# A change to a kernel

A Trainium2 kernel in raw Bass. Each change is traced through the code before it is run; then its result is given, and at the end why.

## The inputs

From the reference program:

~~~python
D_MODEL = 1024
BATCH = 1
SEQ = 512
DEPTH = 1
CTX_LEN = 256
GRID_W = 64
HEAD_DIM = 64
BRANCH_WIDTH = 512
N_BRANCH = 3
A_HEADS = 8
A_KV_HEADS = 2
WINDOW = 128
B_HEADS = 8
B_KV_HEADS = 2
C_HEADS = 4
C_DK = 128
C_DV = 128
CHUNK = 64
BLOCK = 128
D_FF = 2816
CONV_W = 3
ROPE_THETA = 10000.0
AXIS_ROPE_DIM = HEAD_DIM // 2
N_MOD = 6
EPS = 1e-6
NEG_BIG = -1e30
PROJ_SIZES = (A_HEADS * HEAD_DIM, A_KV_HEADS * HEAD_DIM, A_KV_HEADS * HEAD_DIM,
              B_HEADS * HEAD_DIM, B_KV_HEADS * HEAD_DIM, B_KV_HEADS * HEAD_DIM,
              C_HEADS * C_DK, C_HEADS * C_DK, C_HEADS * C_DK, C_HEADS * C_DV, C_HEADS * C_DV,
              N_BRANCH * D_MODEL)
PROJ_WIDTH = sum(PROJ_SIZES)
DEPTH_2 = 2
N_MEM = 256
ROPE_THETA_2 = 500000.0
Q_BLOCK = 128
MLA_HEADS = 8
MLA_NOPE = 64
MLA_ROPE = 32
MLA_V = 64
MLA_Q_LORA = 384
MLA_KV_LORA = 256
SGU_GROUPS = 4
SGU_GROUP_DIM = 64
SGU_WIDTH = SGU_GROUPS * SGU_GROUP_DIM
SGU_CHUNK = 128
DIFF_HEADS = 4
DIFF_QK_DIM = 32
def setup_inputs(seed=0):
    out = dict(first_inputs(seed))
    for name, value in second_inputs(seed + 1).items():
        if name != "x":
            out[name + "_2"] = value
    return out
def setup_inputs(seed=0):
    import zlib
    import numpy as np
    out = dict(_drawn_inputs(seed))
    spreads = {}
    factors = {'norm_mix': 4.802,
     'sink_a': 8.0,
     'qn_b': 8.0,
     'kn_b': 8.0,
     'gn_c': 6.491,
     'b_dw': 4.158,
     'mla_cq_g_2': 8.0,
     'mla_ckv_g_2': 4.38,
     'diff_lam_k1_2': 4.438,
     'diff_lam_k2_2': 3.819,
     'ffn_conv_b_2': 5.833,
     'sgu_norm_g_2': 3.589,
     'sgu_b_s_2': 3.56,
     'diff_sub_g_2': 2.933}
    for name, (base, spread) in spreads.items():
        noise = np.random.default_rng([zlib.crc32(name.encode()), seed]).standard_normal(out[name].shape)
        drawn = base * np.exp(spread * noise) if base else spread * noise
        out[name] = jnp.asarray(drawn.astype(out[name].dtype))
    for name, factor in factors.items():
        out[name] = (out[name] * factor).astype(out[name].dtype)
    return out
~~~

## The kernel

This version passes the check below. Parts that the changes do not touch are left out, as marked.

~~~python
from contextlib import ExitStack
import numpy as np
import concourse.bass as bass
from concourse import mybir
F32 = mybir.dt.float32
F32R = mybir.dt.float32r
I32 = mybir.dt.int32
ALU = mybir.AluOpType
ACT = mybir.ActivationFunctionType
AX = mybir.AxisListType
P = 128
D = 1024
KT = D // P
T = 512
TB = T // P
CT = 256
CB = CT // P
ALLT = CT + T
FF = 2816
FT = FF // P
HD = 64
# ... lines 22 to 31 left out
C_HEADS = 4
SLAB = 16
RING = 4
# ... lines 35 to 37 left out
SQUARES = 4
# ... lines 39 to 72 left out
B2_AT = {}
# ... lines 74 to 77 left out
    B2_AT[_name] = _at
# ... lines 79 to 92 left out
    at, places = 0, {}
# ... lines 94 to 110 left out
def build_program(nc, stream, xT_in, ctxT_in, memT_in, pos_in, const_in, axial_in, par1_in, par2_in, out):
    stack = ExitStack()
    with stack:
# ... lines 114 to 123 left out
        def same_place(name, of, shape, dt, at=0):
            return nc.alloc_sbuf_tensor_at(own_name(name), shape, dt, offset=place[of] + at)
# ... lines 126 to 144 left out
        xT = sb("xT", [P, KT, T])
        hT = sb("hT", [P, KT, T])
        h_lo = same_place("h_lo", "hT", [P, KT, T], F32R)
        h_hi = sb("h_hi", [P, KT, T], F32R)
# ... lines 149 to 160 left out
        class Signal:
            def __init__(self, role, count, shares=None):
                role = shares or role
                if role not in roles:
                    roles[role] = stack.enter_context(nc.semaphore(role))
                self.sem, self.start = roles[role], used_here.get(role, 0)
                used_here[role] = self.start + count
            def at(self, n):
                return n + self.start
# ... lines 170 to 212 left out
            def round_to(self, act, slab, last):
                while self.rounded <= min(slab, last - 1):
                    self.round(act, self.rounded)
                    self.rounded += 1
            def round_second(self, act, slab):
                if self.rounded == slab and slab < self.limit:
                    self.round(act, slab, free=True)
                    self.rounded += 1
# ... lines 221 to 224 left out
            def halve_to(self, dve, slab, last):
                while self.halved <= min(slab, last - 1):
                    self.halve(dve, self.halved)
                    self.halved += 1
# ... lines 229 to 297 left out
        ws = Stream()
        ws.limit, ws.rounded, ws.halved = RING_SLABS, WHOLE_SLABS, WHOLE_SLABS
        def stage(name, tensor=None, scalar=None, vector=None, gpsimd=None, sync=None):
# ... lines 301 to 324 left out
        def keep_busy(pe, times, b):
            for _ in range(times):
                nc.tensor.matmul(bank[:, b, 0:P], con("ident"), con("ident"), start=True, stop=True)
        class Split:
            def __init__(self, hi, lo, whole=None):
                self.whole, self.hi, self.lo, self.ready, self.waited, self.base, self.by_turns = whole, hi, lo, None, 0, 0, None
# ... lines 331 to 426 left out
                return tiles[0][2]["at"] // SLAB
# ... lines 428 to 476 left out
            def gpsimd(pool):
                if norm:
                    norm.gpsimd(pool)
                if pool_also:
                    pool_also(pool)
# ... lines 482 to 486 left out
        def weights_still(at, kts, x, cols=slice(None), first=0):
# ... lines 488 to 618 left out
            def gpsimd(self, pool):
                for k in range(1, 2 * self.halved, 2):
                    j = self.jobs[0]
                    pool.wait_ge(self.upper_ready.sem, self.upper_ready.at(k + 1))
                    nc.gpsimd.tensor_tensor(j["end"][2](k), j["out"](k), j["end"][1](k).bitcast(F32), ALU.subtract)\
                        .then_inc(self.lower_by_pool.sem, 1)
                for n, j in enumerate(self.jobs):
                    if j["end"] and j["end"][0] == "times":
                        for k in range(j["tiles"]):
                            pool.wait_ge(self.normed.sem, self.normed.at(self.starts[n] + k + 1))
                            nc.gpsimd.tensor_tensor(j["out"](k), j["end"][1](k), j["src"](k), ALU.mult)
# ... lines 630 to 670 left out
            def sum(self, pe, n):
                if n == KT - 2:
                    pe.wait_ge(self.first_out.sem, self.first_out.at(1))
                    pe.wait_ge(self.squares_added.sem, self.squares_added.at(KT - 2))
                    nc.tensor.matmul(bank[:, 0, :], con("ones"), self.square_place(0), start=True, stop=False)
                if n == KT - 1:
                    pe.wait_ge(self.square_ready.sem, self.square_ready.at(KT))
                    nc.tensor.matmul(bank[:, 0, :], con("ones"), self.square_place(KT - 1), start=False, stop=True)\
                        .then_inc(self.square_summed.sem, 1)
# ... lines 680 to 693 left out
            def next_rms(self, act):
                if self.to is not None:
                    return
                act.wait_ge(self.next_square_summed.sem, self.next_square_summed.at(KT))
                root_of_mean(act, self.next_scale, bank[:, 1, :]).then_inc(self.next_scale_ready.sem, 1)
# ... lines 699 to 709 left out
            def next_squares(self, act):
                if self.to is not None:
                    return
                for n in range(KT):
                    self.wait_added(act, n)
                    if n >= SQUARES:
                        act.wait_ge(self.next_square_summed.sem, self.next_square_summed.at(n - SQUARES + 1))
                    nc.scalar.activation(self.squares[:, n % SQUARES, :], xT[:, n, :], ACT.Square)\
                        .then_inc(self.next_square_ready.sem, 1)
            def read_first(self, dve):
                dve.wait_ge(self.square_ready.sem, self.square_ready.at(1))
                nc.vector.tensor_copy(self.raw[:, 0, :], bank[:, 0, :]).then_inc(self.first_out.sem, 1)
# ... lines 722 to 734 left out
            def gpsimd(self, pool):
                for n in self.pool_tiles:
                    pool.wait_ge(self.normed.sem, self.normed.at(n + 1))
                    nc.gpsimd.tensor_tensor(xT[:, n, :], xT[:, n, :], self.raw[:, n, :], ALU.add)\
                        .then_inc(self.added_by_pool.sem, 1)
# ... lines 740 to 749 left out
            def vector(dve):
                for n, (raw, _, cos, sin, _) in enumerate(jobs):
                    if n >= 2:
                        dve.wait_ge(roped.sem, roped.at(n - 1))
                    nc.vector.tensor_tensor(work[:, n % 2, :], raw, cos, ALU.mult)
                    dve.wait_ge(rotated.sem, rotated.at(n + 1))
                    nc.vector.tensor_tensor(work[:, 2 + n % 2, :], bank[:, n % 4, :], sin, ALU.mult)\
                        .then_inc(by_sin.sem, 1)
            def gpsimd(pool):
                for n in range(n_jobs):
                    pool.wait_ge(by_sin.sem, by_sin.at(n + 1))
                    nc.gpsimd.tensor_tensor(jobs[n][4], work[:, n % 2, :], work[:, 2 + n % 2, :], ALU.add)\
                        .then_inc(roped.sem, 1)
# ... lines 763 to 909 left out
            def gpsimd(pool):
                for u in range(N):
                    pool.wait_ge(inverse_ready.sem, inverse_ready.at(u + 1))
                    p = probs[:, u % 2, 0:MEM]
                    nc.gpsimd.tensor_tensor(p, p, stat[:, u % 2, 2, 0:1].to_broadcast([P, MEM]), ALU.mult).then_inc(probs_ready.sem, 1)
            stage(name, tensor=tensor, scalar=scalar, vector=vector, gpsimd=gpsimd)
        class Beside:
            def __init__(self, tiles, upto, turns, rounds, table=None, spare=None):
                self.tiles, self.upto, self.turns, self.rounds = tiles, upto, turns, rounds
                self.table, self.spare = table, spare
                self.blocks, self.read = 0, 0
                self.tile_done = Signal("tile_done", len(tiles))
                self.tile_read = Signal("out_by_act", len(tiles))
                self.turned = Signal("rotated", len(turns))
                self.by_sin = Signal("by_sin", len(turns))
# ... lines 925 to 932 left out
                    last = ws.mm(pe, self.tiles[m]["at"] + k, 1, bank[:, 7, :], (h_hi[:, k, :], h_lo[:, k, :]), True, k == 0, k == KT - 1)
# ... lines 934 to 941 left out
            def scalar(self, act, u):
                while self.read < self.upto[u] // KT:
                    tile = self.tiles[self.read]
                    act.wait_ge(self.tile_done.sem, self.tile_done.at(self.read + 1))
                    nc.scalar.activation(tile["out"], bank[:, 7, :], ACT.Copy, scale=tile["scale"]).then_inc(self.tile_read.sem, 1)
                    self.read += 1
                if u in self.rounds:
                    ws.round_to(act, self.rounds[u], ws.limit)
            def sines(self, dve, u):
                if u in self.turns:
                    m = self.turns.index(u)
                    dve.wait_ge(self.turned.sem, self.turned.at(m + 1))
                    nc.vector.tensor_tensor(self.spare, bank[:, 7, :], self.table[:, 1, :], ALU.mult).then_inc(self.by_sin.sem, 1)
            def vector(self, dve, u):
                if u - 1 in self.turns:
                    out = self.tiles[self.turns.index(u - 1)]["out"]
                    nc.vector.tensor_tensor(out, out, self.table[:, 0, :], ALU.mult)
                    dve.drain()
                    nc.vector.tensor_tensor(out, out, self.spare, ALU.add)
                if u in self.rounds:
                    ws.halve_to(dve, self.rounds[u], ws.limit)
        def paired_attention(name, pairs, unit_of, read_out, work, beside, sink=None):
# ... lines 964 to 983 left out
            def tensor(pe):
# ... lines 985 to 992 left out
                def transposes(u, b):
# ... lines 994 to 1008 left out
                    last.then_inc(turned[b].sem, 1)
# ... lines 1010 to 1038 left out
            def scalar(act):
                def exps(u):
                    w = units[u]["width"]
                    if u >= 2:
                        b = len(groups(u - 2)) - 1
                        act.wait_ge(turned[b].sem, turned[b].at(thirds[u - 1] if b == 2 else u - 1))
# ... lines 1045 to 1052 left out
                for u in range(N):
                    if u + 1 < N:
                        exps(u + 1)
                    _, first, end = groups(u)[1]
                    act.wait_ge(turned[1].sem, turned[1].at(u + 1))
# ... lines 1058 to 1060 left out
            def vector(dve):
# ... lines 1062 to 1075 left out
                def copy(u, b):
                    if b < len(groups(u)):
                        _, first, end = groups(u)[b]
                        dve.wait_ge(turned[b].sem, turned[b].at(thirds[u + 1] if b == 2 else u + 1))
                        nc.vector.tensor_copy(probsT[:, u % 2, first * P:end * P], bank[:, 4, 0:(end - first) * P]).then_inc(probs_out[b].sem, 1)
# ... lines 1081 to 1102 left out
            def gpsimd(pool):
                for u in range(N):
                    pool.wait_ge(inverse_ready.sem, inverse_ready.at(u + 1))
                    for g in range(2):
                        p = probs[:, u % 2, g, 0:units[u]["keys"] * P]
                        nc.gpsimd.tensor_tensor(p, p, stat[:, u % 2, 2, g:g + 1].to_broadcast([P, p.shape[1]]), ALU.mult)\
                            .then_inc(probs_ready.sem, 1)
            stage(name, tensor=tensor, scalar=scalar, vector=vector, gpsimd=gpsimd)
        def two_attentions(name, latent, dq, dk, dv, read_latent, read_diff, work, neg_lam):
# ... lines 1112 to 1119 left out
            turned = [Signal(f"turned{g}", N) for g in range(2)]
# ... lines 1121 to 1135 left out
            def tensor(pe):
# ... lines 1137 to 1150 left out
                def transposes(u):
                    for g in range(2):
# ... lines 1153 to 1160 left out
                        last.then_inc(turned[g].sem, 1)
# ... lines 1162 to 1203 left out
            def scalar(act):
                def exps(u):
                    for g in range(2):
                        act.wait_ge(max_ready.sem, max_ready.at(2 * u + g + 1))
                        if u >= 2:
                            act.wait_ge(turned[g].sem, turned[g].at(u - 1))
# ... lines 1210 to 1219 left out
                def copy(u):
                    act.wait_ge(turned[0].sem, turned[0].at(u + 1))
# ... lines 1222 to 1234 left out
            def vector(dve):
# ... lines 1236 to 1256 left out
                def copy(u):
                    dve.wait_ge(turned[1].sem, turned[1].at(u + 1))
# ... lines 1259 to 1284 left out
            def gpsimd(pool):
                for u in range(N):
                    pool.wait_ge(inverse_ready.sem, inverse_ready.at(u + 1))
                    for g in range(2):
                        p = probs[:, u % 2, g, :]
# ... lines 1290 to 1296 stand in the diff
            center_ready = Signal("center_ready", FT)
# ... lines 1298 to 1304 stand in the diff
                for n in range(FT):
                    if n == rest and between:
                        between()
                    if split:
                        split(eng, first_slab + n + SLABS_AHEAD, ws.limit)
                    body(n, n)
            places = x.hi.shape[1]
            rounded = Signal("operand_rounded", FT)
            split = Signal("operand_split", FT)
            used = Signal("operand_used", FT)
            sum_done = post.sum_done if post else Signal("tile_done", KT)
            def down(pe):
# ... lines 1317 to 1322 left out
                pe.wait_ge(split.sem, split.at(EARLY))
# ... lines 1324 to 1333 left out
                for k in range(EARLY, FT - 2):
                    pe.wait_ge(split.sem, split.at(k + 1))
                    for n in range(KT):
                        product(k, n)
                pe.wait_ge(split.sem, split.at(FT))
# ... lines 1339 to 1348 left out
            def tensor(pe):
                def products(n, j):
                    out_ap = pair(j)
                    pe.wait_ge(slab_split, ws.count(first_slab, n) - WHOLE_SLABS)
# ... lines 1353 to 1362 left out
                    last.then_inc(pair_done.sem, 1)
                def two_pairs():
                    ws.first_two(pe, first_slab)
                    pe.wait_ge(banks_free.sem, banks_free.at(2))
                    def part_of(n, k):
# ... lines 1368 to 1373 left out
                        if k == KT - 1 and n % 2:
                            last.then_inc(pair_done.sem, 1)
# ... lines 1376 to 1381 left out
                    for n in range(4):
                        for k in range(TOGETHER, KT):
# ... lines 1384 to 1393 stand in the diff
            def scalar(act):
                def upper(k):
                    act.wait_ge(gated_ready.sem, gated_ready.at(k + 3))
                    if k < EARLY:
                        out = early[:, k, :]
# ... lines 1399 to 1402 left out
                    nc.scalar.activation(out, x.whole[:, k, :], ACT.Copy).then_inc(rounded.sem, 1)
                def first_uppers():
# ... lines 1405 to 1411 stand in the diff
                        col = n + s * FT
                        last = nc.scalar.activation(work[:, j % 2, s, :], out_ap[s], ACT.Identity,
                                                    bias=conv_b(col), scale=conv_w(2 * FT + col))
                    last.then_inc(center_ready.sem, 1)
                    act.wait_ge(banks_free.sem, banks_free.at(n + (1 + per_turn)))
                    s = 0 if on_first else 1
                    nc.scalar.activation(work[:, j % 2, s, :], work[:, j % 2, s, :], func).then_inc(acted.sem, 1)
# ... lines 1419 to 1426 stand in the diff
                    if EARLY <= k + 2 < FT:
                        upper(k + 2)
                    ws.round_to(act, (at_down + k * KT) // SLAB + SLABS_AHEAD, ws.limit)
                outs(act, "act")
                if post:
# ... lines 1432 to 1434 left out
                    ws.round_second(act, (at_down + FT * KT) // SLAB + 1)
                    if not post.left:
                        post.next_squares(act)
                        post.next_rms(act)
            def vector(dve):
                nc.vector.memset(small[:, 255:256], 0.0).then_inc(banks_free.sem, per_turn)
                def lower(k):
                    dve.wait_ge(rounded.sem, rounded.at(k + 1))
                    hi = early[:, k, :] if k < EARLY else x.hi[:, k % places, :]
                    nc.vector.tensor_tensor(x.lo[:, k, :], x.whole[:, k, :], hi.bitcast(F32), ALU.subtract).then_inc(split.sem, 1)
                def first_lowers():
                    for k in range(EARLY):
                        lower(k)
                def taps(n, j):
                    dve.wait_ge(center_ready.sem, center_ready.at(n + 1))
                    out_ap = pair(j)
                    for lo, tap in ((1, 0), (0, 2)):
                        for s in range(2):
                            col = n + (s * FT + tap * 2 * FT)
                            w = work[:, j % 2, s, lo:lo + T - 1]
                            last = nc.vector.scalar_tensor_tensor(w, out_ap[s][:, 1 - lo:T - lo], conv_w(col), w,
                                                                  ALU.mult, ALU.add)
# ... lines 1457 to 1466 stand in the diff
                    ws.halve_to(dve, (at_down + k * KT) // SLAB + SLABS_AHEAD, ws.limit)
                outs(dve, "dve")
                if post:
                    if not post.left:
                        post.read_first(dve)
                    for n in range(KT):
                        post.add_square(dve, n)
                    if post.left:
                        ws.halve_to(dve, (at_down + FT * KT) // SLAB + 1, ws.limit)
                    else:
                        post.vector(dve, (at_down + FT * KT) // SLAB + 1)
            def gpsimd(pool):
                def gate(n, j):
# ... lines 1480 to 1486 stand in the diff
                    post.gpsimd(pool)
            def outs(eng, which):
                for n, (engine, read_out) in enumerate(read_outs):
                    if engine == which:
                        eng.wait_ge(sum_done.sem, sum_done.at(n + 1))
                        read_out(eng, bank[:, n, :])
            def feed(sp):
                if sync:
                    ws.feed(sp, first_slab + FT + RING - 1)
# ... lines 1496 to 1501 left out
        def project(name, at, x, post):
            rounded = Signal("operand_rounded", KT)
            x.ready = Signal("operand_split", KT)
            def tensor(pe):
                keep_busy(pe, 12, 7)
                for n in range(KT):
# ... lines 1508 to 1510 left out
                    if n >= 2:
# ... lines 1512 to 1518 stand in the diff
                    nc.scalar.activation(x.hi[:, k, :], x.whole[:, k, :], ACT.Copy).then_inc(rounded.sem, 1)
                for n in range(KT):
# ... lines 1521 to 1529 stand in the diff
                    dve.wait_ge(rounded.sem, rounded.at(k + 1))
                    nc.vector.tensor_tensor(x.lo[:, k, :], x.whole[:, k, :], x.hi[:, k, :].bitcast(F32), ALU.subtract)\
# ... lines 1532 to 1542 stand in the diff
            first_k, first_v, first_q = at_k // SLAB, at_v // SLAB, AT_QUERY // SLAB
            AHEAD = (4, 5, 6, 7, 0, 1, 2, 3)
# ... lines 1545 to 1547 left out
            mem_squares = hT[:, 0:4, :].rearrange("p k (e n) -> p (k e) n", e=2)
            mem_scale = hT[:, 4, 0:MEM]
            rounded = Signal("operand_rounded", KT)
            x.ready = Signal("operand_split", KT)
# ... lines 1552 to 1568 left out
            def tensor(pe):
# ... lines 1570 to 1590 left out
                def next_sums(which):
                    for n in which:
                        if n == 0:
                            pe.wait_ge(post.scale_ready.sem, post.scale_ready.at(1))
                        pe.wait_ge(post.next_square_ready.sem, post.next_square_ready.at(n + 1))
                        nc.tensor.matmul(bank[:, 0, :], con("ones"), post.squares[:, n % SQUARES, :], start=n == 0, stop=n == KT - 1)\
                            .then_inc(post.next_square_summed.sem, 1)
# ... lines 1598 to 1654 left out
            def scalar(act):
                def leave(n):
                    nc.scalar.activation(post.raw[:, n, :], bank[:, n, :], ACT.Copy).then_inc(y_left.sem, 1)
# ... lines 1658 to 1664 left out
                def next_squares(which):
                    for n in which:
                        act.wait_ge(added.sem, added.at(n + 1))
                        if n >= SQUARES:
                            act.wait_ge(post.next_square_summed.sem, post.next_square_summed.at(n - SQUARES + 1))
                        nc.scalar.activation(post.squares[:, n % SQUARES, :], xT[:, AHEAD[n], :], ACT.Square)\
                            .then_inc(post.next_square_ready.sem, 1)
                def round_h(which):
                    for k in which:
                        act.wait_ge(h_normed.sem, h_normed.at(k + 1))
                        nc.scalar.activation(h_hi[:, k, :], hT[:, k, :], ACT.Copy).then_inc(h_rounded.sem, 1)
# ... lines 1676 to 1682 left out
                for g in range(2):
                    nc.scalar.activation(post.squares[:, 2 + g, :], x.whole[:, REST + g, :], ACT.Square).then_inc(sub_squared.sem, 1)
# ... lines 1685 to 1736 left out
            def vector(dve):
                def new_x(n):
# ... lines 1739 to 1743 left out
                    nc.vector.tensor_tensor(xT[:, t, :], xT[:, t, :], post.raw[:, t, :], ALU.add).then_inc(added.sem, 1)
# ... lines 1745 to 1752 left out
                def lower(k):
                    dve.wait_ge(rounded.sem, rounded.at(k + 1))
                    nc.vector.tensor_tensor(x.lo[:, k, :], x.whole[:, k, :], x.hi[:, k, :].bitcast(F32), ALU.subtract)\
                        .then_inc(x.ready.sem, 1)
# ... lines 1757 to 1785 left out
                dve.wait_ge(post.scale_ready.sem, post.scale_ready.at(1))
# ... lines 1787 to 1806 left out
        def scan_branch(keys, gates, q, v, y, work):
# ... lines 1808 to 1829 left out
            def split(ap, m):
# ... lines 1831 to 2187 left out
        with ExitStack() as s:
# ... lines 2189 to 2280 left out
            norm = Norms([
                dict(src=lambda k: xT[:, k, :], tiles=KT, cols=T, ones=con("ones"), inv=1.0 / D,
                     gain=lambda k: gain_x[:, k, 0:1], out=lambda k: hT[:, k, :],
                     end=("split", split_hi, split_lo, lambda k: mod[:, k, 0:1])),
                dict(src=lambda k: ctxT[:, k, :], tiles=KT, cols=CT, ones=con("ones"), inv=1.0 / D,
                     gain=lambda k: gain_x[:, k, 1:2], out=lambda k: hcT[:, k, :],
                     end=("split", lambda k: hc_hi[:, k, :], lambda k: hc_lo[:, k, :], lambda k: mod[:, k, 1:2]))],
                squares, x_scales, load_context, loaded=(1, ctx_in), splits=[(h, 0), (hc, KT)], given=True)
# ... lines 2289 to 2310 left out
        def load_x(sp):
            sp.dma_start(axial[:, :, :], axial_in).then_inc(axial_loaded.sem, 16)
            ws.feed(sp, FRONT + 5)
            sp.dma_start(xT[:, :, :], xT_in).then_inc(x_again.sem, 16)
        with ExitStack() as here:
# ... lines 2316 to 2318 left out
            with ExitStack() as f:
                cg = same_place("cg", "gates", [P, C_HEADS, T], F32)
                work = same_place("ropeB", "gates", [P, 2, T], F32, C_HEADS * T * 4)
                squares = tmp("squaresB", [P, 6, T], f)
# ... lines 2323 to 2374 left out
                turns = [(kA[:, CT:ALLT], 4)] + [(qkB[:, n, :], None) for n in range(4)] + [(kB[:, CT:ALLT], None)]
# ... lines 2376 to 2439 left out
        with ExitStack() as here:
# ... lines 2441 to 2539 left out
            def angles(dve, n):
                two_pi = 2 * np.pi
                parts, left = [], two_pi
# ... lines 2543 to 2571 left out
            merged_parts = Split(h_hi, same_place("merged_lo", "merged", [P, KT, T], F32R), merged)
            linear("out", [("dve", T, weights_still(B1_AT["out"] + n * KT, KT, merged_parts), residual(n)) for n in range(KT)],
                   banks=7, operands=[merged_parts], sync=load_positions,
# ... lines 2575 to 2592 stand in the diff
            squares = tmp("squaresF", [P, SQUARES, T], here)
            scales = tmp("scalesF", [P, 2, T], here)
            up_down("1", B1_AT, ACT.Silu, False, col(par1, PAR1["conv_w"]), col(par1, PAR1["conv_b"]),
                    lambda h: Norms([dict(src=lambda k: xT[:, k, :], tiles=KT, cols=T, ones=con("ones"), inv=1.0 / D,
                                          gain=lambda k: gain_f[:, k:k + 1], out=lambda k: hT[:, k, :],
                                          end=("split", split_hi, split_lo, lambda k: mod[:, 3 * KT + k, 0:1]))],
                                    squares, scales, splits=[(h, 0)]),
                    lambda n: ("dve", lambda dve, ps: nc.vector.scalar_tensor_tensor(
                        xT[:, n, :], ps, mod[:, 5 * KT + n, 0:1], xT[:, n, :], ALU.mult, ALU.add)))
# ... lines 2602 to 2607 left out
        mix = tmp("mix", [P, KT, T], phase)
        mix_lo = same_place("mix_lo", "mix", [P, KT, T], F32R)
        raw = tmp("raw", [P, KT, T], phase)
        squares2 = tmp("squares2", [P, SQUARES, T], phase)
        scales2 = tmp("scales2", [P, 2, T], phase)
        def p2(name, n=1, at=0):
            return par2[:, PAR2[name] + at:PAR2[name] + at + n]
        def one_norm(name, src, gain, out, tiles=KT, cols=T, ones="ones", width=D, end=None):
            return dict(src=src, tiles=tiles, cols=cols, ones=con(ones), inv=1.0 / width, gain=gain, out=out, end=end)
        class Lead:
            def __init__(self, gain, squares, scales, post=None, final_gain=None, at_end=None):
                self.gain, self.squares, self.post, self.final_gain, self.at_end = gain, squares, post, final_gain, at_end
                self.scale, self.first_scale = scales[:, 0, :], squares(0, 1)
                self.sums = 1 if post else 2
                self.normed = Signal("normed", KT if post else 0)
                self.added = Signal("added_by_dve", KT if post else 0)
                self.upper_ready = Signal("upper_ready", KT)
                self.lower_ready = Signal("lower_ready", KT)
                self.square_ready = Signal("square_ready", self.sums * KT)
                self.squares_added = Signal("squares_added", self.sums)
                self.square_summed = Signal("square_summed", 1)
                self.first_root = Signal("next_scale_ready", 1 if final_gain else 0)
                self.product_ready = Signal("sum_read", 1 if final_gain else 0)
                self.root_ready = Signal("scaled", 1 if final_gain else 0)
                self.scale_ready = Signal("scale_ready", 1)
                self.turned = Signal("rotated", 1)
                self.column_ready = Signal("sum_read_by_act", 1)
            def scalar(self, act):
                for k in range(KT):
                    if self.post:
                        act.wait_ge(self.added.sem, self.added.at(k + 1))
                    nc.scalar.activation(h_hi[:, k, :], xT[:, k, :], ACT.Identity, scale=self.gain(k)).then_inc(self.upper_ready.sem, 1)
                    nc.scalar.activation(self.squares(0, k), xT[:, k, :], ACT.Square).then_inc(self.square_ready.sem, 1)
                    if self.final_gain:
                        nc.scalar.activation(self.squares(1, k), xT[:, k, :], ACT.Square, scale=self.final_gain(k))\
                            .then_inc(self.square_ready.sem, 1)
            def vector(self, dve, halves):
# ... lines 2645 to 2651 left out
                def add(k):
                    dve.wait_ge(self.normed.sem, self.normed.at(k + 1))
                    nc.vector.tensor_tensor(xT[:, k, :], xT[:, k, :], post.raw[:, k, :], ALU.add).then_inc(self.added.sem, 1)
                def lower(k):
                    dve.wait_ge(self.upper_ready.sem, self.upper_ready.at(k + 1))
                    nc.vector.scalar_tensor_tensor(h_lo[:, k, :], xT[:, k, :], self.gain(k), h_hi[:, k, :].bitcast(F32),
                                                   ALU.mult, ALU.subtract).then_inc(self.lower_ready.sem, 1)
                def total(k):
                    for m in range(self.sums):
                        dve.wait_ge(self.square_ready.sem, self.square_ready.at(self.sums * k + m + 1))
# ... lines 2662 to 2686 left out
                if self.final_gain:
# ... lines 2688 to 2692 left out
                    nc.vector.tensor_tensor(self.scale, self.scale, self.first_scale, ALU.mult).then_inc(self.scale_ready.sem, 1)
                halves[1]()
                dve.wait_ge(self.scale_ready.sem, self.scale_ready.at(1))
            def sum(self, pe):
                for m in range(self.sums):
                    pe.wait_ge(self.squares_added.sem, self.squares_added.at(m + 1))
                    last = nc.tensor.matmul(bank[:, 6 + m, :], con("ones"), self.squares(m, 0), start=True, stop=True)
                last.then_inc(self.square_summed.sem, 1)
            def root(self, act):
                act.wait_ge(self.square_summed.sem, self.square_summed.at(1))
                if self.final_gain:
                    root_of_mean(act, self.first_scale, bank[:, 6, :]).then_inc(self.first_root.sem, 1)
                    act.wait_ge(self.product_ready.sem, self.product_ready.at(1))
                    root_of_mean(act, self.scale, self.scale).then_inc(self.root_ready.sem, 1)
                else:
                    root_of_mean(act, self.scale, bank[:, 6, :]).then_inc(self.scale_ready.sem, 1)
            def turn(self, pe):
                pe.wait_ge(self.scale_ready.sem, self.scale_ready.at(1))
                for tb in range(TB):
                    last = nc.tensor.matmul(bank[:, 7, tb:tb + 1], self.scale[:, tb * P:(tb + 1) * P], con("ident", 1), start=True, stop=True)
                last.then_inc(self.turned.sem, 1)
            def columns(self, act, dst):
                act.wait_ge(self.turned.sem, self.turned.at(1))
                nc.scalar.activation(dst, bank[:, 7, 0:TB], ACT.Copy).then_inc(self.column_ready.sem, 1)
            def times_final(self, dve, k):
                nc.vector.scalar_tensor_tensor(xT[:, k, :], xT[:, k, :], self.final_gain(k), self.first_scale, ALU.mult, ALU.mult)
        def layer_body(l, post_before):
# ... lines 2720 to 2722 left out
            def load_params(sp):
# ... lines 2724 to 2727 left out
            with ExitStack() as here:
# ... lines 2729 to 2734 left out
                with ExitStack() as s:
# ... lines 2736 to 2744 left out
                    if l == 0:
                        lead = Lead(lambda k: both_gains[:, k:k + 1], lambda m, k: (raw if m else q)[:, k, :], scales2,
                                    final_gain=lambda k: p1("norm_final", 1, k))
                    else:
                        lead = Lead(lambda k: p2("mix_pre", 1, k), lambda m, k: q[:, k, :], scales2, post=post_before)
# ... lines 2750 to 2817 left out
                    def rope_one(dve, n):
                        _, raw_ap, _, _, cos, sin = ropes[n]
                        dve.wait_ge(turned_by.sem, turned_by.at(n + 1))
                        nc.vector.tensor_tensor(mix[:, 3 + n % 2, :], bank[:, 6 + n % 2, :], sin, ALU.mult).then_inc(by_sin.sem, 1)
# ... lines 2822 to 2900 left out
                    def columns_wait(dve):
                        dve.wait_ge(lead.column_ready.sem, lead.column_ready.at(1))
# ... lines 2903 to 2964 left out
                with ExitStack() as a:
# ... lines 2966 to 2968 left out
                    units = [dict(scores=[(q[:, 2 * t + g, tb * P:(tb + 1) * P], k[:, 2 * t + g, :]) for g in range(2)],
                                  values=[[v[:, j, t, g * 64:(g + 1) * 64] for g in range(2)] for j in range(TB)])
# ... lines 2971 to 2978 stand in the diff
                def issue(self, sp):
                    sp.dma_start(self.dst, memT_in).then_inc(self.loaded.sem, 16)
            with ExitStack() as here:
# ... lines 2982 to 2984 left out
                mem_lo = same_place("mem_lo", "memT", [P, KT, MEM], F32R)
                mem_hi = tmp("mem_hi", [P, KT, MEM], here, F32R)
                mix_and_memory(Split(h_hi, mix_lo, mix), PostNorm(lambda n: p2("mix_post", 1, n), raw, squares2, scales2, by_pool=False),
                               memT, mem_hi, mem_lo, lambda j: k[:, j, :],
                               lambda half, tb: v[:, tb, 2 * half:2 * half + 2, :].rearrange("p h n -> p (h n)"),
# ... lines 2990 to 3003 stand in the diff
            ws.base, ws.fed, ws.begun, ws.rounded, ws.halved = ws.base + slabs, ws.fed - slabs, 0, ws.rounded - slabs, ws.halved - slabs
# ... lines 3005 to 3009 left out
    def put(name, a, at=0):
# ... lines 3011 to 3063 left out
def weight_stream(w):
    blocks = []
    def still(m, cols, tiles=None):
# ... lines 3067 to 3082 left out
    pair = [np.r_[g * HD:(g + 1) * HD, (g + 4) * HD:(g + 5) * HD] for g in range(4)]
    still(w_in, tiles(12, 1536))
    moving(w_in[:, 3072:3584], 4)
    for at in (0, 768):
# ... lines 3087 to 3136 left out
def host_layout(w):
# ... lines 3138 to 3141 left out
    par1 = table(PAR1, PAR1_W, dict(
# ... lines 3143 to 3145 left out
        conv_w=conv_cols(w["w_dw"][0]), conv_b=cols(w["b_dw"][0]), norm_final=cols(w["norm_final"]),
        sink=rows(w["sink_a"][0])))
    par2 = []
    for l in range(LAYERS):
        lam_init = 0.8 - 0.6 * np.exp(-0.3 * l)
        par2.append(table(PAR2, PAR2_W, dict(
# ... lines 3152 to 3154 left out
            ffn_pre=cols(w["ffn_pre_g_2"][l]), ffn_post=cols(w["ffn_post_g_2"][l]),
            conv_w=conv_cols(w["ffn_conv_w_2"][l]), conv_b=cols(w["ffn_conv_b_2"][l]),
# ... lines 3157 to 3175 left out
~~~

## The check

Each version is built for the chip and then run in the instruction-level simulator with its race detector on. The run must end, and the outputs must be finite and agree with the reference within bounds. A version can fail by a data race, a semaphore race, a deadlock, NaN or inf, wrong values, a read of memory that it has not written, or a refusal by the build. The simulator fills memory that was never written with NaN and refuses most reads of bytes that still belong to an earlier tile. The race detector takes semaphore waits and drains, with what follows from them, as order. Queue order serves between TensorE's matmuls and transposes, except in the row-tile case below; on another engine it does not order a compute instruction's write after an earlier compute instruction's read, whatever the distance. It also counts as data races, when nothing orders them, two engines on one PSUM bank and 32-partition quadrant, reads included; two matmuls from different row tiles of one tiling mode into one bank and quadrant; and two Pool instructions in which different Q7 cores both read or both write the same 16 partitions, the cores being counted from each operand's start partition. A wait on an engine's compute instruction covers its earlier compute instructions. Most reads of SBUF or PSUM bytes last written under another tensor's name are refused, padding included.

## Change 1, to the kernel above

~~~diff
--- before.py
+++ after.py
@@ -1290,7 +1290,7 @@
                         nc.gpsimd.tensor_tensor(p, p, stat[:, u % 2, 2, g:g + 1].to_broadcast([P, T]), ALU.mult)\
                             .then_inc(probs_ready.sem, 1)
             stage(name, tensor=tensor, scalar=scalar, vector=vector, gpsimd=gpsimd)
-        def ffn(name, at, h, conv_w, conv_b, func, on_first, gated, work, norm, at_down, x, early, read_outs=(), post=None, sync=None):
+        def ffn(name, at, h, conv_w, conv_b, func, on_first, gated, work, norm, at_down, x, early, read_outs=(), post=None, sync=None, lead=None):
             EARLY = 2
             per_turn, rest = RING, RING + FT % RING
             pair_done = Signal("pair_done", FT)
@@ -1298,7 +1298,10 @@
             banks_free = Signal("banks_free", FT + per_turn)
             acted = Signal("acted", FT)
             gated_ready = Signal("gated", FT + 2)
+            pair_scaled = Signal("pair_scaled", FT) if lead else pair_done
             first_slab = at // SLAB
+            if lead:
+                h.ready, h.waited = lead.lower_ready, 0
             def pair(j):
                 return [bank[:, 2 * (j % 4) + s, :] for s in range(2)]
             def loop(eng, body, split=None, between=None):
@@ -1384,10 +1387,17 @@
                             first = part_of(n, k)
                             if n == 2 and k == TOGETHER:
                                 first.then_inc(slab_begun, 1)
-                norm.sums(pe, range(1))
-                keep_busy(pe, 10 if norm.given else 16, 5)
+                if lead:
+                    keep_busy(pe, 10, 3)
+                else:
+                    norm.sums(pe, range(1))
+                    keep_busy(pe, 16, 5)
                 two_pairs()
+                if lead:
+                    lead.sum(pe)
                 for j in range(2, FT):
+                    if lead and j == 3:
+                        pe.wait_ge(lead.scale_ready.sem, lead.scale_ready.at(1))
                     products(j, j)
                 ws.begun += FT - 2
                 down(pe)
@@ -1405,7 +1415,7 @@
                     for k in range(EARLY):
                         upper(k)
                 def centers(n, j):
-                    act.wait_ge(pair_done.sem, pair_done.at(n + 1))
+                    act.wait_ge(pair_scaled.sem, pair_scaled.at(n + 1))
                     act.wait_ge(gated_ready.sem, gated_ready.at(n + 1))
                     out_ap = pair(j)
                     for s in range(2):
@@ -1419,8 +1429,15 @@
                 if not post:
                     logs_with_exps(act)
                 ws.round_to(act, first_slab, ws.limit)
-                norm.halfway_scalar = lambda act: ws.round_second(act, first_slab + 1)
-                norm.scalar(act)
+                if lead:
+                    ws.round_second(act, first_slab + 1)
+                    lead.scalar(act)
+                    ws.round_to(act, first_slab + 2, ws.limit)
+                    lead.root(act)
+                    ws.round_to(act, first_slab + 3, ws.limit)
+                else:
+                    norm.halfway_scalar = lambda act: ws.round_second(act, first_slab + 1)
+                    norm.scalar(act)
                 loop(act, centers, ws.round_to, first_uppers)
                 logs_with_exps(act)
                 for k in range(FT):
@@ -1457,10 +1474,26 @@
                         if tap == 0:
                             dve.drain()
                     last.then_inc(banks_free.sem, 1)
+                def scale_pair(n):
+                    dve.wait_ge(pair_done.sem, pair_done.at(n + 1))
+                    for out_ap in pair(n):
+                        last = nc.vector.tensor_tensor(out_ap, out_ap, lead.scale, ALU.mult)
+                    last.then_inc(pair_scaled.sem, 1)
+                def scaled_taps(n, j):
+                    if n >= 2:
+                        scale_pair(n)
+                    taps(n, j)
                 ws.halve_to(dve, first_slab, ws.limit)
-                norm.halfway_vector = lambda dve: ws.halve_to(dve, first_slab + 1, ws.limit)
-                norm.vector(dve)
-                loop(dve, taps, ws.halve_to, first_lowers)
+                if lead:
+                    ws.halve_to(dve, first_slab + 1, ws.limit)
+                    lead.vector(dve, [lambda: ws.halve_to(dve, first_slab + 2, ws.limit), lambda: None])
+                    scale_pair(0)
+                    scale_pair(1)
+                    ws.halve_to(dve, first_slab + 3, ws.limit)
+                else:
+                    norm.halfway_vector = lambda dve: ws.halve_to(dve, first_slab + 1, ws.limit)
+                    norm.vector(dve)
+                loop(dve, scaled_taps if lead else taps, ws.halve_to, first_lowers)
                 for k in range(FT):
                     if EARLY <= k + 2 < FT:
                         lower(k + 2)
@@ -1480,7 +1513,8 @@
                     pool.wait_ge(acted.sem, acted.at(n + 1))
                     nc.gpsimd.tensor_tensor(gated(n), work[:, j % 2, 0, :], work[:, j % 2, 1, :], ALU.mult)\
                         .then_inc(gated_ready.sem, 1)
-                norm.gpsimd(pool)
+                if not lead:
+                    norm.gpsimd(pool)
                 nc.gpsimd.memset(small[:, 254:255], 0.0).then_inc(gated_ready.sem, 2)
                 loop(pool, gate)
                 if post and not post.left:
@@ -1512,7 +1546,6 @@
                         post.sum(pe, n - 2)
                 post.sum(pe, KT - 2)
                 post.sum(pe, KT - 1)
-                post.next_sums(pe)
             def scalar(act):
                 ws.round_to(act, at // SLAB, ws.limit)
                 for k in range(KT):
@@ -1521,9 +1554,6 @@
                     ws.round_to(act, (at + n * KT + KT - 1) // SLAB + SLABS_AHEAD, ws.limit)
                     post.square(act, n)
                 post.rms(act)
-                ws.round_second(act, (at + KT * KT) // SLAB + 1)
-                post.next_squares(act)
-                post.next_rms(act)
             def vector(dve):
                 ws.halve_to(dve, at // SLAB, ws.limit)
                 for k in range(KT):
@@ -1532,11 +1562,8 @@
                         .then_inc(x.ready.sem, 1)
                 for n in range(KT):
                     ws.halve_to(dve, (at + n * KT + KT - 1) // SLAB + SLABS_AHEAD, ws.limit)
-                    if n == 0:
-                        post.read_first(dve)
                     post.add_square(dve, n)
-                post.vector(dve, (at + KT * KT) // SLAB + 1)
-            stage(name, tensor=tensor, scalar=scalar, vector=vector, gpsimd=post.gpsimd)
+            stage(name, tensor=tensor, scalar=scalar, vector=vector)
         def mix_and_memory(x, post, memT, mem_hi, mem_lo, k_out, v_out, h_gain, sub_gain, sync):
             TILES, REST = 4, KT - 2
             at, at_k, at_v = B2_AT["mix"], B2_AT["mk"], B2_AT["mv"]
@@ -2575,18 +2602,19 @@
                    also={("dve", 0): mod_end, ("dve", 2): lambda dve: angles(dve, 0), ("dve", 4): lambda dve: angles(dve, 1),
                          ("act", 6): sines}, pe_also={0: lambda pe: mod_reduce(pe, MOD_GROUPS - 1)})
         branches.close()
-        def up_down(which, at, func, on_first, conv_w, conv_b, norm_of, down_out=None, post=None, work=None, sync=None, early_of=None):
+        def up_down(which, at, func, on_first, conv_w, conv_b, norm_of, down_out=None, post=None, work=None, sync=None, early_of=None, lead_of=None):
             with ExitStack() as here:
                 gated = tmp(f"gated{which}", [P, FT, T], here)
                 if work is None:
                     work = tmp(f"conv{which}", [P, 3, 2, T], here)
                 h = Split(h_hi, h_lo)
+                lead = lead_of and lead_of(gated)
                 ffn(f"up_down{which}", at["up"], h, conv_w, conv_b, func, on_first,
                     lambda n: gated[:, bass.ds(n, 1), :].rearrange("p o n -> p (o n)") if not isinstance(n, int)
-                    else gated[:, n, :], work, norm_of(h), at["down"], Split(h_hi, same_place(f"gated_lo{which}", f"gated{which}", [P, FT, T], F32R),
+                    else gated[:, n, :], work, norm_of and norm_of(h), at["down"], Split(h_hi, same_place(f"gated_lo{which}", f"gated{which}", [P, FT, T], F32R),
                                                            gated), same_place(f"early{which}", early_of or f"conv{which}",
                                                                                [P, 2, T], F32R, 4 * T * 4),
-                    [down_out(n) for n in range(KT)] if down_out else (), post and post(), sync)
+                    [down_out(n) for n in range(KT)] if down_out else (), post and post(), sync, lead)
         def col(table, start):
             return lambda n: table[:, bass.ds(n + start, 1)] if not isinstance(n, int) else table[:, n + start:n + start + 1]
         with ExitStack() as here:
@@ -2971,8 +2999,6 @@
                              for t in range(4) for tb in range(TB)]
                     two_attentions("attention", units, dq, dk, dv, lambda t: mix[:, t, :], lambda n: mix[:, 6 + n, :],
                                    (two(raw, 0), two(h_spare, 0), stat, two(raw, 4), h_spare[:, 4:8, :], diff_stat), neg_lam)
-            def post(gain):
-                return PostNorm(lambda n: p2(gain, 1, n), raw, squares2, scales2)
             class Memory:
                 def __init__(self, dst):
                     self.loaded, self.dst = Signal("memory_loaded", 16), dst
@@ -2990,14 +3016,14 @@
                                lambda t: p2("mem_pre", 1, t), gain_sub, Memory(memT[:, :, :]))
                 memory_attention("memory", raw, k, v, (mem_hi, mem_lo), mix,
                                  (squares2, tmp("probsT3", [P, 2, MEM], here), tmp("stat3", [P, 2, 3, 1], here)))
-            project("mem_out", B2_AT["mo"], Split(h_hi, mix_lo, mix), post("mem_post"))
+            memory_post = PostNorm(lambda n: p2("mem_post", 1, n), raw, squares2, scales2, left=4)
+            project("mem_out", B2_AT["mo"], Split(h_hi, mix_lo, mix), memory_post)
             up_down("2", B2_AT, ACT.Gelu_apprx_tanh, True, col(par2, PAR2["conv_w"]), col(par2, PAR2["conv_b"]),
-                    lambda h: Norms([one_norm("x", lambda t: xT[:, t, :], lambda t: p2("ffn_pre", 1, t), lambda t: hT[:, t, :],
-                                              end=("split", split_hi, split_lo, None))], squares2, scales2, splits=[(h, 0)],
-                                    given=True),
+                    None,
                     post=lambda: ends.append(PostNorm(lambda n: post_gain[:, n:n + 1], raw, squares2, scales2, to=out if last else None,
                                                       left=0 if last else 4)) or ends[-1],
-                    sync=None if last else load_params, work=mix[:, 0:4, :].rearrange("p (u s) n -> p u s n", u=2), early_of="mix")
+                    sync=None if last else load_params, work=mix[:, 0:4, :].rearrange("p (u s) n -> p u s n", u=2), early_of="mix",
+                    lead_of=lambda gated: Lead(lambda t: p2("ffn_pre", 1, t), lambda m, t: gated[:, KT + t, :], scales2, post=memory_post))
         slabs, ends = RING_SLABS, [None]
         for l in range(LAYERS):
             assert ws.begun == slabs
~~~

### Trace

1. The diff, hunk by hunk.
- `ffn` gains `lead=None`, a new role `pair_scaled` (FT = 22), and `h.ready = lead.lower_ready`.
- PE: `keep_busy` moves to bank 3. `lead.sum` (bank 6) follows `two_pairs`, and j = 3 waits `scale_ready`.
- ScalarE: `centers` waits `pair_scaled`. `lead.scalar` and `lead.root` replace `norm.scalar`, with slab roundings +1, +2, +3.
- VectorE: `lead.vector`, then `scale_pair` in place in PSUM on each pair.
- Pool: `norm.gpsimd` is skipped.
- `project` loses `next_sums`, `next_squares`, `next_rms`, `read_first`, `post.vector` and the Pool body.
- `up_down` gains `lead_of`, and the local `post(gain)` goes. `memory_post` has `left=4`. The new Lead puts its squares in `gated[:, 8..15, :]` and its scale in `scales2[:, 0, :]`.

2. Arithmetic. `h_hi` and `h_lo` now hold gain·x without the root. The root is per token, which is the free column, and the ones matmul gives every partition the same value. Scaling the product [P, 512] by `lead.scale` [P, 512] is therefore the same function, and it happens before `centers` and `taps`. The values agree.

3. Is `scale_pair` legal? `nc.vector.tensor_tensor(out_ap, out_ap, lead.scale, ALU.mult)` has one PSUM input, one SBUF input and a 4-byte PSUM output. The Trainium skill's PSUM page allows one PSUM tensor input on VectorE and 4-byte writes. It is legal.

4. Is `scale_pair` ordered?
- n = 0 and 1 run before the loop. n = 2 runs after taps(1), and n = 21 after taps(20).
- VectorE waits `pair_done.at(n + 1)`, and ScalarE waits `pair_scaled.at(n + 1)`.
- `taps` re-reads the pair on VectorE after `center_ready.at(n + 1)`, which ScalarE raises only after `pair_scaled`. That wait closes the same-engine read after write.
- `lead.scale` is ready because `lead.vector` ends with `dve.wait_ge(self.scale_ready.sem, ...)`.
- The increment on the second multiply covers the first. No gap is seen.

5. Banks on PE. `two_pairs` uses 0 to 3, j = 2 uses 4 and 5, `lead.sum` uses 6, and j = 3 uses 6 and 7.
- `lead.sum` waits `squares_added`. That follows all eight squares, each behind `added.at(k + 1)`, so VectorE has normalised every tile before banks 4 to 7 are written.
- j = 3 waits `scale_ready`, which ScalarE raises after its read of bank 6.
- `keep_busy(pe, 10, 3)` follows `post.sum(KT - 1)`, which waits `square_ready` at 8, and `post.sum(KT - 2)`, which waits `squares_added` at 6. Who copies tile 3 out under `left=4` is in left-out lines, so that read is not fully shown.

6. Does removing `read_first` starve `first_out`? `post.sum` at n = 6 waits `first_out.at(1)`, and the printed increment is in `read_first`. `ffn` also skips `read_first` when `post.left` is set and still runs `add_square`. Who raises `first_out` on the left path lies in left-out lines. No fault can be claimed here.

7. Lead's squares in `gated`. ScalarE writes `gated[:, 8, :]` to `gated[:, 15, :]` first, and VectorE then sums them. Pool's gate n = 8 waits `acted`, behind `center_ready`, `pair_scaled` and `scale_ready`, hence after `lead.sum` read the total. The write after read is closed by that chain.

8. Slab order. ScalarE does `lead.scalar` before rounding +2, and VectorE's `halves[0]` needs +2. Were `halves[0]` called before the adds, ScalarE would wait for `added` and VectorE for the rounding. Its place is in left-out lines, so this stays undecided.

9. Counts of the new Lead's semaphores. A `Signal` takes `self.start = used_here.get(role, 0)` and then `used_here[role] = self.start + count`, so a count declared above the increments made leaves every later Signal of that role waiting too high. With `post=memory_post` and no `final_gain`:
- `normed`, `added`, `upper_ready`, `lower_ready`, `square_ready`: 8 each. The printed methods raise `added`, `upper_ready`, `lower_ready` and `square_ready` 8 times.
- `square_summed` 1, by `lead.sum`. `scale_ready` 1, by `lead.root`.
- `next_scale_ready`, `sum_read`, `scaled`: 0.
- `self.turned = Signal("rotated", 1)`, unconditional, is raised only in `turn`.
- `self.column_ready = Signal("sum_read_by_act", 1)`, unconditional, is raised only in `columns`.

10. Does the new `ffn` call `turn` or `columns`? PE calls `lead.sum`, ScalarE `lead.scalar` and `lead.root`, VectorE `lead.vector`. None of these, as printed, calls `turn` or `columns`. Two roles are therefore declared one higher than they are raised, once per layer.

11. Follow it. Suppose `rotated` stands at R when layer 0 reaches this `ffn`. The Lead records start R and leaves `used_here` at R + 1, while the semaphore stays at R. Layer 1 then builds its own Lead with `turned` start R + 1, and `columns` waits `turned.at(1)` = R + 2. `turn` raises the semaphore only to R + 1. The `sum_read_by_act` role goes the same way: `columns_wait` on VectorE waits S + 2 where `columns` gives S + 1.

12. Could the counts be reset between layers? The printed rebase touches only `ws`. A reset inside the unprinted part of `stage` cannot be excluded, but the conditional counts such as `1 if final_gain else 0` indicate that exact accounting is relied on.

13. Could a later increment rescue the wait? Later `rotated` raises by PE could let ScalarE through late, by the wrong increment. Every later wait of that role still sits one above its own raise, so the last one in the run is never met. For `columns` itself, ScalarE is stuck unless PE runs on without it.

14. Weighing. The scaling, banks and scratch squares close. The certain mismatch is the pair of unconditional counts, `rotated` and `sum_read_by_act`, never raised by the Lead in `ffn`. The first stop is expected in layer 1, when `columns` waits one increment too many. Ranked below it are the unseen `first_out` and `halves[0]`, which would also stall. The forecast is a hang.

Verdict before the run: it deadlocks (chance of passing: 20 in 100).

### Result

The version deadlocked.

~~~text
DeadlockException: Deadlock detected!
simulate(): machine quiescent with 25 timeline(s) still parked — deadlock:
  core 0 I-16870: parked on SemWait { wait: SyncWait { sync_type: semaphore, id: 136, ant_name: Some("square_ready"), wait_mode: sem_ge_imm, wait_value: Some(91), wait_reg: None }, receive_overhead_ns: 29 }
  core 0 I-17198: parked on SemWait { wait: SyncWait { sync_type: semaphore, id: 110, ant_name: Some("slab_begun"), wait_mode: sem_ge_imm, wait_value: Some(146), wait_reg: None }, receive_overhead_ns: 0 }
  core 0 I-17254: parked on SemWait { wait: SyncWait { sync_type: semaphore, id: 167, ant_name: Some("rotated"), wait_mode: sem_ge_imm, wait_value: Some(26), wait_reg: None }, receive_overhead_ns: 8 }
  core 0 I-17403: parked on SemWait { wait: SyncWait { sync_type: semaphore, id: 111, ant_name: Some("slab_rounded"), wait_mode: sem_ge_imm, wait_value: Some(142), wait_reg: None }, receive_overhead_ns: 7 }
[cut]
~~~

## Trying a fix

Step 9's unraised counts, followed in step 11, are the fault. The `rotated` wait for 26 fits ScalarE in layer 1's `columns`; the `slab_rounded` and `square_ready` waits are likely its followers. A repair can count both roles only for the Leads that turn; `post` cannot tell them apart.

~~~diff
--- before.py
+++ after.py
@@ -2659,6 +2659,4 @@
                 self.root_ready = Signal("scaled", 1 if final_gain else 0)
                 self.scale_ready = Signal("scale_ready", 1)
-                self.turned = Signal("rotated", 1)
-                self.column_ready = Signal("sum_read_by_act", 1)
             def scalar(self, act):
                 for k in range(KT):
@@ -2774,6 +2772,8 @@
                         lead = Lead(lambda k: both_gains[:, k:k + 1], lambda m, k: (raw if m else q)[:, k, :], scales2,
                                     final_gain=lambda k: p1("norm_final", 1, k))
+                        lead.turned, lead.column_ready = Signal("rotated", 1), Signal("sum_read_by_act", 1)
                     else:
                         lead = Lead(lambda k: p2("mix_pre", 1, k), lambda m, k: q[:, k, :], scales2, post=post_before)
+                        lead.turned, lead.column_ready = Signal("rotated", 1), Signal("sum_read_by_act", 1)
                     h.ready = lead.lower_ready
                     in_scale = tmp("in_scale", [P, TB], s)
~~~

Only the two attention Leads now declare `rotated`, once each, with `sum_read_by_act` beside it, and they raise each once. The Lead in `ffn` leaves both roles where their semaphores stand, so layer 1's `columns` and `columns_wait` ask for reachable counts. No memory or semaphore is added. The risk is a left-out use of `turned` on the `ffn` Lead, or a second fault in layer 1, such as a race on banks or squares with left-out readers. Chance of passing: 86 in 100.

The patched version passed the check.

The pass confirms that the two surplus counts made the deadlock. Where `rotated` was parked is still likely only, and the patched version was not run on a chip. The patch cures the fault and adds no wait; a constructor argument for the counts would serve too. The try's statement that the attention Leads raise each role once rests on calls of `turn` and `columns` in left-out lines; the pass bears it out for the simulator only as far as their waits are met. The forecast's "Only the two attention Leads now declare `rotated`" is false: `Beside` still has `Signal("rotated", len(turns))`.

## Why change 1 failed

The rule comes from `Signal`: a declared count above the increments really made sets the waits of the role's next user too high, because that user starts from the declared total, and the run hangs if such a wait is not met by a later raise. Before change 1, every printed Lead was built in `layer_body` for the attention, where `columns_wait` reads `column_ready`, so the unconditional counts in `Lead.__init__` were right for each caller.

A chip would be harmed too: an engine waits for a value that is never reached, and the Trainium skill's page on debugging hangs lists unsatisfiable semaphore waits as a cause of hangs.

The trace in hindsight. Steps 9, 10 and 11 decided it, and they hold.

Step 13 holds for `rotated`: the role's last wait in the run, in layer 1's `rope_one`, is for its Signal's full count, so it asks for one more than the role ever gets. An earlier wait may be met late by a later raise, as the step allows, so it does not settle that `columns` is where the run stops.

Step 8 rested on left-out lines, as did steps 5 and 6 in part; the pass of the patched version, which leaves `halves[0]` and `first_out` untouched, settles those doubts for the simulator. Step 12's doubt about a reset is answered too: the patched version changes only those two declarations, so no reset had cleared their excess.

To carry over. When a class that declares semaphore counts in its constructor is reused from a new caller that skips some of its methods, match each declared count with the increments that this caller really issues.
